# A change to a kernel

A Trainium2 kernel in raw Bass. Each change is traced through the code before it is run; then its result is given, and at the end why.

## The inputs

From the reference program:

~~~python
D_MODEL = 1024
BATCH = 1
SEQ = 512
DEPTH = 4
CHUNK = 64
N_MIXERS = 3
CONV_A_WIDTH = 31
CONV_C_WIDTH = 3
SGU_BLOCK = 128
SGU_HEADS = 8
SGU_WIDTH = 2 * D_MODEL
SGU_GROUP = SGU_WIDTH // SGU_HEADS
D_FF = -(-8 * D_MODEL // (3 * 256)) * 256
D_PLE = 256
ALPHA = (2 * DEPTH) ** 0.25
BETA = (8 * DEPTH) ** -0.25
LN_EPS = 1e-5
N_A = (DEPTH + 2) // 3
N_B = (DEPTH + 1) // 3
N_C = DEPTH // 3
kernel_name = "interleaved_conv_sgu_shortconv_deepnorm_trunk"
_drawn_inputs = setup_inputs
def setup_inputs(seed: int = 0) -> dict:
    key = jax.random.key(seed)
    ks = jax.random.split(key, 32)
    f32 = jnp.float32
    def nrm(k, shape, scale):
        return jax.random.normal(k, shape, f32) * scale
    D, E = D_MODEL, SGU_WIDTH
    return {
        "x": nrm(ks[0], (BATCH, SEQ, D), 1.0),
        "p": nrm(ks[1], (DEPTH, BATCH, SEQ, D_PLE), 1.0),
        "a_w_pw1": nrm(ks[2], (N_A, D, 2 * D), D ** -0.5),
        "a_b_pw1": nrm(ks[3], (N_A, 2 * D), 0.02),
        "a_w_dw": nrm(ks[4], (N_A, CONV_A_WIDTH, D), CONV_A_WIDTH ** -0.5),
        "a_b_dw": nrm(ks[5], (N_A, D), 0.02),
        "a_ln_g": 1.0 + nrm(ks[6], (N_A, D), 0.02),
        "a_ln_b": nrm(ks[7], (N_A, D), 0.02),
        "a_w_pw2": nrm(ks[8], (N_A, D, D), BETA * D ** -0.5),
        "b_w_in": nrm(ks[9], (N_B, D, 2 * E), D ** -0.5),
        "b_b_in": nrm(ks[10], (N_B, 2 * E), 0.02),
        "b_ln_g": 1.0 + nrm(ks[11], (N_B, E), 0.02),
        "b_ln_b": nrm(ks[12], (N_B, E), 0.02),
        "b_w_s": nrm(ks[13], (N_B, SGU_HEADS, SGU_BLOCK, SGU_BLOCK), SGU_BLOCK ** -0.5),
        "b_b_s": 1.0 + nrm(ks[14], (N_B, SGU_HEADS, SGU_BLOCK), 0.02),
        "b_w_out": nrm(ks[15], (N_B, E, D), BETA * E ** -0.5),
        "c_w_in": nrm(ks[16], (N_C, D, 3 * D), D ** -0.5),
        "c_w_conv": nrm(ks[17], (N_C, CONV_C_WIDTH, D), CONV_C_WIDTH ** -0.5),
        "c_w_out": nrm(ks[18], (N_C, D, D), BETA * D ** -0.5),
        "ln1_g": 1.0 + nrm(ks[19], (DEPTH, D), 0.02),
        "ln1_b": nrm(ks[20], (DEPTH, D), 0.02),
        "ln2_g": 1.0 + nrm(ks[21], (DEPTH, D), 0.02),
        "ln2_b": nrm(ks[22], (DEPTH, D), 0.02),
        "ffn_w_gate": nrm(ks[23], (DEPTH, D, D_FF), D ** -0.5),
        "ffn_w_up": nrm(ks[24], (DEPTH, D, D_FF), D ** -0.5),
        "ffn_w_down": nrm(ks[25], (DEPTH, D_FF, D), BETA * D_FF ** -0.5),
        "ple_w_gate": nrm(ks[26], (DEPTH, D, D), D ** -0.5),
        "ple_w_proj": nrm(ks[27], (DEPTH, D_PLE, D), D_PLE ** -0.5),
        "ple_norm_g": 1.0 + nrm(ks[28], (DEPTH, D), 0.02),
    }
def setup_inputs(seed=0):
    import zlib
    import numpy as np
    out = dict(_drawn_inputs(seed))
    spreads = {}
    factors = {'a_b_pw1': 8.0,
     'a_b_dw': 8.0,
     'a_ln_g': 54.896,
     'a_ln_b': 55.532,
     'b_b_in': 8.0,
     'b_ln_g': 64.0,
     'b_ln_b': 64.0,
     'b_b_s': 64.0,
     'ple_norm_g': 3.228,
     'ln1_g': 3.374,
     'ln1_b': 3.429,
     'ln2_g': 3.327,
     'ln2_b': 3.459}
    for name, (base, spread) in spreads.items():
        noise = np.random.default_rng([zlib.crc32(name.encode()), seed]).standard_normal(out[name].shape)
        drawn = base * np.exp(spread * noise) if base else spread * noise
        out[name] = __import__('jax').numpy.asarray(drawn.astype(out[name].dtype))
    for name, factor in factors.items():
        out[name] = (out[name] * factor).astype(out[name].dtype)
    return out
~~~

## The kernel

This version passes the check below. Parts that the changes do not touch are left out, as marked.

~~~python
from contextlib import ExitStack
import concourse.bass as bass
from concourse import mybir
ALU = mybir.AluOpType
ACT = mybir.ActivationFunctionType
F32 = mybir.dt.float32
F32R = mybir.dt.float32r
P = 128
BANK = 512
D_MODEL = 1024
SEQ = 512
DEPTH = 4
CHUNK = 64
X_PIECES = ((0, 1), (1, 1), (2, 2), (4, 2), (6, 2))
TAPS_A = 31
TAPS_C = 3
PHASES = 4
ROWS = P // PHASES
# ... lines 19 to 32 stand in the diff
D_FF = 2816
D_PLE = 256
ALPHA = (2 * DEPTH) ** 0.25
EPS = 1e-5
DT = D_MODEL // P
FT = D_FF // P
ET = SGU_WIDTH // P
TT = SEQ // P
PAD = TAPS_A - 1
UK = 2
RING = 6
TILES = 4
# ... lines 45 to 50 left out
PAIR_UNITS = 2
SPLIT_AT = 2 * PLAIN
WORK = 3
class Group:
    def __init__(self, stage, index, g, unit, units, mark):
        self.stage, self.index, self.g, self.unit, self.units, self.mark = stage, index, g, unit, units, mark
# ... lines 57 to 61 left out
    def end(self):
        return self.mark + self.units - 1 + TILES
class Stage:
    def __init__(self, kind, layer, k_tiles):
        self.kind, self.layer, self.k_tiles = kind, layer, k_tiles
        self.groups = []
        self.src0 = self.gate0 = self.prod0 = self.norm = self.apply = self.out0 = None
def plan():
    stages, freed = [], {}
    at = {"unit": 0, "g": 0, "mark": 0, "x": DT, "gate": 0, "prod": 0, "halves": 0, "apply": 0, "whole": 0, "pair": 0}
    def stage(kind, layer, k_tiles, n_groups, source=DT, skip=None, first=0):
# ... lines 73 to 75 left out
        s.gate0, s.prod0 = at["gate"], at["prod"]
# ... lines 77 to 114 left out
    def write(s, tiles=DT):
        s.out0 = at["x"]
        at["x"] += tiles
    for layer in range(DEPTH):
        width = DT
# ... lines 120 to 127 stand in the diff
            table_g = at["g"]
            freed[table_g] = ("rowsum_saved", 1)
# ... lines 130 to 134 left out
            for q, g in enumerate(s.mix_g):
                freed[g] = ("uf_ready", TILES * (q + 1))
# ... lines 137 to 161 left out
def trunk(nc, ins, out):
    stages, totals, freed = plan()
# ... lines 164 to 167 left out
    with ctx:
        base = [nc.sbuf_base]
# ... lines 170 to 173 left out
        def also(name, words, dt, at):
            return nc.alloc_sbuf_tensor_at(name, [P, words], dt, offset=at)
        raw, raw_at = sb("raw", RING * UK * BANK)
        w_lo = also("w_lo", RING * UK * BANK, F32R, raw_at)
        w_hi, hi_at = sb("w_hi", RING * UK * BANK, F32R)
        w_hi_f32 = also("w_hi_f32", RING * UK * BANK, F32, hi_at)
        xf, _ = sb("xf", DT * SEQ)
        a_hi, a_at = sb("a_hi", DT * SEQ, F32R)
# ... lines 182 to 188 stand in the diff
        tmp, tmp_at = sb("tmp", 6 * SEQ)
        sums_lo = also("sums_lo", 2 * SEQ, F32R, tmp_at + 4 * 4 * SEQ)
        mean, mean_at = sb("mean", SEQ)
        var, _ = sb("var", SEQ)
        mean_var = also("mean_var", 2 * SEQ, F32R, mean_at)
        pair_sums = also("pair_sums", 2 * SEQ, F32, mean_at)
        rstd, rstd_at = sb("rstd", SEQ)
        ysum = also("ysum", SEQ, F32R, rstd_at)
# ... lines 197 to 207 left out
        def tiles(t, m, n=1, width=SEQ):
            return t[:, m * width:(m + n) * width]
        def tile3(t, m, n, width=SEQ):
            return tiles(t, m, n, width).rearrange("p (n s) -> p n s", n=n)
        def many(ap, n):
            return ap.rearrange("p (o w) -> p o w", o=1).broadcast_to([P, n, ap.shape[1]])
        def bank(g, j, n=1):
            b = (g % 2) * TILES + j
            return psum[:, b * BANK:(b + n) * BANK]
# ... lines 217 to 225 left out
            return bank(g, 0, TILES).rearrange("p (h q n s) -> p h q n s", h=2, q=2, n=2)[:, :, q]
        def by_tiles(grp):
# ... lines 228 to 234 stand in the diff
        def by_halves(t, m):
            return tiles(t, m, 2).rearrange("p (n h s) -> p h n s", n=2, h=2)
        def gate_lo(m):
            return (h_hi, DT + m) if m < 6 else (h_lo, DT + m - 6)
        def norm_lo(s, m):
            return gate_lo(m) if s.kind == "ffn_out" else (a_lo, m)
        def normed_tile(s, m):
            return (h_f32, CONV_Y + m) if s.kind == "conv_in" else (xf, m)
# ... lines 243 to 245 left out
        def col(name, vec, m=0):
            c = ROW0[name] + vec * DT + m
            return prm[:, c:c + 1]
        HL = FT
        CONV_AT = 8 * SEQ
        CW = PAD + SEQ + 2
        conv_x = h_f32[:, CONV_AT:CONV_AT + DT * CW].rearrange("p (m s) -> p m s", m=DT)
        CONV_Y = HL + 8
        PROJ, PROJ_SQ = DT, 0
        V_BIAS, ROW_SUM, B_S, W_T, W_S = HL + 10, HL + 14, HL + 16, HL + 18, HL + 20
        def u_tile(f):
            return (8 + f, h_hi, 8 + f) if f < FT - 8 else (HL + 8 + f - (FT - 8), h_lo, 8 + f - (FT - 8))
        p_raw = tile3(a_f32, 2, 2).rearrange("p n s -> p (n s)")
        pt_hi, pt_lo = tiles(a_hi, 4, 2), tiles(a_hi, 6, 2)
# ... lines 260 to 294 stand in the diff
            h, n_v = SEGMENTS[i][1], SEQ // PHASES
            return (0, n_v) if h is None else (h * n_v // 2, n_v // 2)
        def segment_bank(s, i, r):
            return bank(s.taps_g + i % 2, r)[:, 0:segment_span(i)[1]]
        def moves(s, i, groups):
            n, (v0, n_v) = SEGMENTS[i][0], segment_span(i)
            y = by_phase(tiles(h_f32, CONV_Y + QUADS[n]))
            return [(rows(y, r)[:, PHASES - 1 - j, v0:v0 + n_v], rows(segment_bank(s, i, r), j))
                    for r in groups for j in range(PHASES)]
        HIGH, LOW = (2, 3), (0, 1)
        def moved(s, i):
# ... lines 306 to 319 stand in the diff
            hi, lo = (tiles(h_hi, at + 2 * c, 2) for at in (SUM_HI, SUM_LO))
            return hi, lo
        def sum_f32(c):
            return tiles(h_f32, SUM_LO + 2 * c, 2).rearrange("p (n s) -> p n s", n=TILES)
# ... lines 324 to 375 left out
        def hi_freed(u):
            for s in stages:
                if s.kind == "ffn_pairs" and 0 <= u - s.groups[-1].unit - PAIR_UNITS < RING:
                    end = s.groups[-1].unit + PAIR_UNITS
# ... lines 380 to 383 left out
        def sem(name):
            return ctx.enter_context(nc.semaphore(name))
# ... lines 386 to 388 left out
        pe_done = sem("pe_done")
# ... lines 390 to 392 left out
        prod_ready = sem("prod_ready")
# ... lines 394 to 399 left out
        pair_out = sem("pair_out")
# ... lines 401 to 409 left out
        z_ready = sem("z_ready")
        sq_ready = sem("sq_ready")
# ... lines 412 to 427 left out
        half_std = sem("half_std")
        half_norm = sem("half_norm")
# ... lines 430 to 447 stand in the diff
        rms_done = sem("rms_done")
# ... lines 449 to 464 left out
        rowsum_saved = sem("rowsum_saved")
        mix_done = sem("mix_done")
        uf_ready = sem("uf_ready")
# ... lines 468 to 473 left out
        const_ready = sem("const_ready")
# ... lines 475 to 482 left out
        dve_step = sem("dve_step")
# ... lines 484 to 490 stand in the diff
                self.eng, self.s, self.n = eng, s, 0
            def add(self, ins_):
                ins_.then_inc(self.s, 1)
                self.n += 1
# ... lines 495 to 521 left out
        def _(sp):
# ... lines 523 to 528 left out
            def parts_of(s, grp, k0):
                rows, whole = slice(k0, k0 + UK), slice(None)
# ... lines 531 to 553 left out
            def load_rows():
                n_dma = 0
                for name, n in ROW_LIST:
                    ap = ins[name]
                    ap = ap.rearrange("a b n -> (a b n)") if len(ap.shape) == 3 else ap.rearrange("a n -> (a n)")
                    rows = ap.rearrange("(r c) -> r c", c=P)
                    r, end = ROW0[name], ROW0[name] + n * DT
# ... lines 561 to 616 left out
        def _(pe):
# ... lines 618 to 634 left out
            def take_half(g):
                if g >= 2:
                    name, count = freed[g - 2]
# ... lines 638 to 645 left out
            def unit_by_k(s, grp, ku, waits, last=None, between=None):
                slot, by_token = (grp.unit + ku) % RING, s.kind == "sgu_v"
# ... lines 648 to 678 left out
            def unit_by_tile(s, grp, ku, waits):
                slot, by_token = (grp.unit + ku) % RING, s.kind == "sgu_v"
# ... lines 681 to 704 left out
            def centre(s):
                pe.wait_ge(moved_high, moved(s, CENTRE_IN - 1))
                pe.wait_ge(moved_low, moved(s, CENTRE_IN - 1))
                pe.wait_ge(ysum_ready, s.layer // 3 + 1)
                for h in range(2):
# ... lines 710 to 716 stand in the diff
                pe.wait_ge(conv_sums, 4 * (s.layer // 3) + 2 * h + 2)
                pe.matmul(hcol(half_bank(s, h, 1), h), ones[:, :], hcol(tiles(tmp, 4), h), start=True, stop=True)\
# ... lines 719 to 731 stand in the diff
                pe.wait_ge(pe_done, s.groups[-1].end())
                for i, (n, h) in enumerate(SEGMENTS):
                    if i < 2:
                        take_half(s.taps_g + i)
                    else:
                        pe.wait_ge(moved_high, moved(s, i - 2))
# ... lines 738 to 755 stand in the diff
                pe.wait_ge(y_ready, 2 * s.norm + h + 1)
# ... lines 757 to 788 left out
            def half_by_k(s, grp, ku, h, normed=None, between=None):
                slot = (grp.unit + ku) % RING
# ... lines 791 to 805 left out
            def half_by_tile(s, grp, ku, h, signal, normed=None):
                slot = (grp.unit + ku) % RING
# ... lines 808 to 936 left out
            def embed(s):
                name, count = freed[s.groups[0].g - 1]
# ... lines 939 to 1016 left out
        def _(act):
# ... lines 1018 to 1026 left out
            def split(u):
# ... lines 1028 to 1030 left out
                act.copy(hi_u[u % RING], raw_u[u % RING]).then_inc(hi_ready, 1)
            split_end = [0]
            def pair_hi(u):
# ... lines 1034 to 1037 left out
                act.copy(x_hi, raw_u[u % RING][:, HALF:4 * HALF]).then_inc(pair_x_hi, 1)
                act.wait_ge(pair_sums_ready, pair_count(u))
                act.copy(s_hi, sums).then_inc(hi_ready, 1)
                split_end[0] = u + 1
            def split_to(end):
                for u in range(split_end[0], min(end, totals["unit"])):
                    split(u)
                split_end[0] = max(end, split_end[0])
            act.copy(ones_r[:, :], ones[:, :]).then_inc(prm_ready, 1)
            act.wait_ge(first_landed, 32)
            act.copy(hi_u[0][:, 0:BANK], raw_u[0][:, 0:BANK]).then_inc(first_hi, 1)
            for m in range(DT):
                if m == 1:
                    act.wait_ge(raw_landed[0], 32)
                    act.copy(hi_u[0][:, BANK:2 * BANK], raw_u[0][:, BANK:2 * BANK]).then_inc(hi_ready, 1)
# ... lines 1053 to 1056 left out
                act.copy(tiles(h_hi, m), tiles(xf, m)).then_inc(x_hi_ready, 1)
            split_to(RING)
            act.wait_ge(prm_t_done, ROW_TILES)
            act.copy(prm[:, 0:N_ROWS], psum[:, TILES * BANK:TILES * BANK + N_ROWS]).then_inc(prm_ready, 1)
            act.wait_ge(prm_ready, 2)
            def load_silu():
                own.settle()
                own.add(act.activation(small[:, 121:122], ones[:, 0:1], ACT.Silu))
# ... lines 1065 to 1101 stand in the diff
                    .then_inc(centre_saved, 1)
            def conv_squares(s):
                z0 = Z_READY * (s.layer // 3)
                act.wait_ge(z_ready, z0 + 3)
                act.activation(tiles(tmp, 0, TILES), tiles(h_f32, CONV_Y, TILES), ACT.Square).then_inc(sq_ready, 1)
            def conv_square(s, m):
                act.wait_ge(z_ready, Z_READY * (s.layer // 3) + m)
                act.activation(square(m), tiles(h_f32, CONV_Y + m), ACT.Square).then_inc(sq_ready, 1)
            def conv_half_square(s, i):
                m, h = QUADS[SEGMENTS[i][0]], SEGMENTS[i][1]
                act.wait_ge(z_ready, Z_READY * (s.layer // 3) + i + 2)
                act.activation(hcol(square(m), h), hcol(tiles(h_f32, CONV_Y + m), h), ACT.Square).then_inc(sq_ready, 1)
            def embed(s, k):
                act.wait_ge(pt_done, 2 * s.layer + k + 1)
                act.copy(tiles(pt_hi, k), bank(s.groups[0].g + 1, k)).then_inc(pt_hi_ready, 1)
# ... lines 1117 to 1129 left out
            def half_moments(s, h):
# ... lines 1131 to 1133 left out
                act.copy(hcol(mean, h), at).then_inc(half_mean, 1)
# ... lines 1135 to 1156 left out
            def last_group(s):
# ... lines 1158 to 1172 left out
                half_root(s, 1)
                split_more()
# ... lines 1175 to 1193 stand in the diff
                half_root(s, 1)
                for q in range(TILES):
                    half_affine_pair(s, 1, q)
            def hi_of(ready, count, out, tile):
                act.wait_ge(ready, count)
                act.copy(out, tile).then_inc(x_hi_ready, 1)
# ... lines 1200 to 1205 left out
            def plain_hi(s, grp):
                act.wait_ge(prod_ready, s.prod0 + grp.index + 1)
                act.copy(tiles(h_hi, 2 * grp.index, 2), tiles(h_f32, HL + 2 * grp.index, 2)).then_inc(prod_hi, 1)
            def pairs_first(s, p):
                act.wait_ge(pe_done, s.groups[p].end())
                if PAIRS * s.layer + p >= 2:
                    act.wait_ge(pair_prod, PAIRS * s.layer + p - 1)
                act.copy(piece(pair_work(p), 1), piece(bank(s.groups[p].g, 0), 0)).then_inc(pair_first, 1)
            def pairs_gate(s, p):
                act.wait_ge(pair_out, PAIRS * s.layer + p + 1)
                gate = tiles(pair_work(p), 1)
                act.activation(gate, gate, ACT.Silu, scale=-1.0).then_inc(pair_gate, 1)
            def ffn_in(s):
# ... lines 1219 to 1221 left out
                for c in range(TILES):
                    act.wait_ge(token_sums, TILES * s.layer + c + 1)
                    act.copy(token_sum(c)[0], tiles(h_f32, SUM_LO + 2 * c, 2)).then_inc(token_hi, 1)
# ... lines 1225 to 1243 left out
            def hidden_split(s, ku):
                act.wait_ge(pe_done, s.groups[0].mark)
                act.wait_ge(pair_prod, PAIRS * s.layer + 2 * (ku - PLAIN) + 2)
                act.copy(tiles(h_hi, 2 * ku, 2), tiles(h_f32, HL + 2 * ku, 2)).then_inc(hidden_hi, 1)
            def epilogue(s, grp):
                g = grp.g
                if s.kind == "conv_in":
                    for i in range(2):
                        act.wait_ge(pe_done, grp.tile(2 + i))
# ... lines 1253 to 1267 stand in the diff
                        save_centre(s)
                        move(s, CENTRE_IN)
# ... lines 1270 to 1273 left out
                if s.kind == "short_in":
                    act.wait_ge(pe_done, grp.tile(1))
                    act.copy(tiles(tmp, 2 * (g % 2), 2), bank(g, 0, 2)).then_inc(gate_ready, 1)
                if s.kind == "short_gate":
                    act.wait_ge(prod_ready, s.prod0 + grp.index + 1)
                    for m in range(TILES * grp.index, TILES * (grp.index + 1)):
                        act.copy(tiles(a_hi, m), tiles(h_f32, CONV_Y + m)).then_inc(x_hi_ready, 1)
                if s.kind == "sgu_u":
                    for j in range(TILES):
                        f = TILES * grp.index + j
                        act.wait_ge(pe_done, grp.tile(j))
                        ins_ = act.activation(tiles(h_f32, u_tile(f)[0]), bank(g, j), ACT.Gelu_apprx_tanh,
                                              bias=col("b_b_in", f // DT, f % DT))
                        own.add(ins_) if j < TILES - 1 else ins_.then_inc(gelu_u, 1)
# ... lines 1288 to 1299 left out
                if s.kind == "ple_gate":
                    if grp.index == 1:
                        act.wait_ge(upd_ready, DT * s.layer + TILES)
                    if s is stages[-1] and grp.index == 1:
                        act.wait_ge(out_t_done, 1)
                        act.copy(out_sb(*OUT_PARTS[0]), out_psum(*OUT_PARTS[0])).then_inc(out_copied, 1)
# ... lines 1306 to 1365 left out
            for s in stages:
# ... lines 1367 to 1376 left out
                    ffn_in(s) if s.kind == "ffn_in" else ffn_pairs(s)
                    continue
# ... lines 1379 to 1389 stand in the diff
            act.copy(out_sb(*OUT_PARTS[1]), out_psum(*OUT_PARTS[1])).then_inc(out_copied, 1)
            act.wait_ge(out_t_done, 3)
            act.copy(out_sb(*OUT_PARTS[2])[:, 0:2], out_psum(*OUT_PARTS[2], 0, 2)).then_inc(out_last, 1)
        @block.vector
        def _(dve):
            own = Steps(dve, dve_step)
            def lo_of(ready, count, out_lo, x, out_hi):
                dve.wait_ge(ready, count)
                dve.tensor_tensor(out_lo, x, out_hi.bitcast(F32), ALU.subtract).then_inc(x_ready, 1)
# ... lines 1399 to 1436 left out
            def pair_outputs(s, p):
                grp, work = s.groups[p], pair_work(p)
                halves = bank(grp.g, 0, TILES)
                def up_first():
                    dve.wait_ge(pe_done, grp.end())
# ... lines 1442 to 1449 left out
                def gate():
                    dve.tensor_tensor(blocks2(piece(work, 2, 2)), many(piece(work, 3), 2), blocks2(piece(halves, 4, 2)), ALU.add)\
                       .then_inc(pair_out, 1)
                return up_first, up_second, up_last, gate
            def pair_product(s, p):
# ... lines 1455 to 1457 left out
                dve.tensor_tensor(tiles(h_f32, HL + SPLIT_AT + p), tiles(work, 0), tiles(work, 1), ALU.mult).then_inc(pair_prod, 1)
            def first_weight_lo(a, ready, done):
                dve.wait_ge(ready, 1)
                part = slice(a * BANK, (a + 1) * BANK)
                dve.tensor_tensor(lo_u[0][:, part], raw_u[0][:, part], hi_u[0][:, part].bitcast(F32), ALU.subtract)\
                   .then_inc(done, 1)
            for m in range(0, DT, UK):
# ... lines 1465 to 1471 left out
                for i in range(m, m + UK):
# ... lines 1473 to 1475 left out
                    lo_of(x_hi_ready, i + 1, tiles(h_lo, i), tiles(xf, i), tiles(h_hi, i))
            lo_to(RING)
# ... lines 1478 to 1488 stand in the diff
            def conv_bias(s, m):
# ... lines 1490 to 1498 stand in the diff
                for m in range(2):
                    own.add(dve.scalar_tensor_tensor(tiles(tmp, 4 + m), conv_tile(2 + m), conv_bias(s, 2 + m), conv_tile(m),
# ... lines 1501 to 1516 stand in the diff
                dve.scalar_tensor_tensor(y, y, conv_bias(s, m), part(mean[:, :]), ALU.add, ALU.subtract).then_inc(z_ready, 1)
            def conv_sums_of(s):
# ... lines 1519 to 1524 stand in the diff
                place_centred(s, 2)
                place_centred(s, 3)
                wait_moved(s, 2)
                place_centred(s, 4)
                dve.wait_ge(z_ready, z0 + 3)
# ... lines 1530 to 1536 stand in the diff
                own.add(dve.tensor_tensor(sum_z, sum_z, conv_tile(4), ALU.add))
                own.settle(back=1)
                own.add(dve.tensor_tensor(sum_sq, tiles(tmp, 0), tiles(tmp, 1), ALU.add))
# ... lines 1540 to 1558 stand in the diff
                dve.wait_ge(z_ready, Z_READY * c + i + 2)
                own.settle()
                ins_ = dve.tensor_tensor(hcol(tiles(tmp, 5), h), hcol(tiles(tmp, 5), h), hcol(conv_tile(m), h), ALU.add)
                ins_.then_inc(conv_sums, 1) if last else own.add(ins_)
# ... lines 1563 to 1569 stand in the diff
            def conv_norm(s):
# ... lines 1571 to 1593 left out
                for q in range(1, TILES):
# ... lines 1595 to 1604 stand in the diff
                        dve.wait_ge(enter_done, TILES * (s.layer // 3) + 2 * q + 2)
# ... lines 1606 to 1608 left out
                    own.add(dve.scalar_tensor_tensor(z, z, ALPHA, pair_bank(grp.g, q, h), ALU.mult, ALU.add))
# ... lines 1610 to 1625 left out
            def half_centre(s, h):
                dve.wait_ge(centre_kept, 2 * s.norm + h + 1)
                z = tile3h(xf, 0, 4, h)
                dve.tensor_tensor(z, z, many(hcol(mean, h), 4), ALU.subtract).then_inc(z_centred, 1)
# ... lines 1630 to 1651 left out
            def half_sums_of(s, h):
# ... lines 1653 to 1655 left out
                for j in range(TILES if h == 0 else 0):
                    dve.wait_ge(z_pair, 4 * n + 2 * h + j // 2 + 1)
                    own.settle()
                    ins_ = dve.tensor_tensor(t5, t5, hcol(tiles(xf, TILES + j), h), ALU.add)
# ... lines 1660 to 1831 left out
            def gated_input(s, grp):
                gate = tiles(tmp, 2 * (grp.g % 2), 2)
                dve.wait_ge(gate_ready, s.gate0 + grp.index + 1)
                for i in range(2):
                    m = 2 * grp.index + i
                    ins_ = dve.scalar_tensor_tensor(conv_x[:, m, PAD:PAD + SEQ], bank(grp.g, i),
# ... lines 1838 to 1841 left out
            def sum_tokens(s, c):
                x = lambda part, h: tile3h(xf, TILES * part, TILES, h)
                out = sum_f32(c)
                if c == 0:
                    ins_ = dve.tensor_tensor(out, x(0, 0), x(0, 1), ALU.subtract)
                elif c == 1:
                    ins_ = dve.tensor_tensor(out, x(1, 1), x(0, 1), ALU.subtract)
                else:
                    dve.wait_ge(token_sums, TILES * s.layer + c)
                    ins_ = dve.scalar_tensor_tensor(out, sum_f32(c - 1), -1.0, x(c - 2, 0), ALU.mult, ALU.subtract)
# ... lines 1852 to 1904 left out
            def epilogue(s, grp):
# ... lines 1906 to 1910 left out
                if s.kind == "short_in":
                    m0 = 2 * grp.index
                    dve.wait_ge(gate_ready, s.gate0 + grp.index + 1)
                    dve.wait_ge(pe_done, grp.end())
                    dve.tensor_tensor(conv_x[:, m0:m0 + 2, PAD:PAD + SEQ], banks3(g, 2, 2),
                                      three(tiles(tmp, 2 * (g % 2), 2), 2), ALU.mult).then_inc(prod_ready, 1)
                    dve.wait_ge(prod_ready, s.prod0 + grp.index + 1)
                    own.settle()
                    convolve(s, m0, "c_w_conv", 0, 0, TAPS_C, TAPS_C, None)
# ... lines 1920 to 1931 stand in the diff
                        gated_input(s, s.groups[2])
# ... lines 1933 to 1952 stand in the diff
                        conv_sums_of(s)
                        conv_norm(s)
                if s.kind == "short_gate":
                    own.settle()
                    y4 = tiles(h_f32, CONV_Y + TILES * grp.index, 4)
                    dve.wait_ge(pe_done, grp.end())
                    dve.tensor_tensor(y4, y4, bank(g, 0, 4), ALU.mult).then_inc(prod_ready, 1)
                    for m in range(TILES * grp.index, TILES * (grp.index + 1)):
                        lo_of(x_hi_ready, s.out0 + m + 1, tiles(a_lo, m), tiles(h_f32, CONV_Y + m), tiles(a_hi, m))
                if s.kind == "sgu_v":
                    q = grp.index
                    vq = v[:, :, q * BANK:(q + 1) * BANK]
                    if q == 0:
                        dve.wait_ge(sgu_landed, 48)
                        dve.wait_ge(rowsum_done, 1)
                        dve.tensor_scalar(tiles(h_f32, ROW_SUM, 2), bank(s.table_g, 2, 2), float(D_MODEL), None,
                                          ALU.mult).then_inc(rowsum_saved, 1)
                        dve.wait_ge(rowsum_saved, 1)
                    dve.wait_ge(pe_done, grp.end())
# ... lines 1972 to 2087 left out
~~~

## The check

Each version is built for the chip and then run in the instruction-level simulator with its race detector on. The run must end, and the outputs must be finite and agree with the reference within bounds. A version can fail by a data race, a semaphore race, a deadlock, NaN or inf, wrong values, a read of memory that it has not written, or a refusal by the build. The simulator fills memory that was never written with NaN and refuses most reads of bytes that still belong to an earlier tile.

## Change 1, to the kernel above

~~~diff
--- before.py
+++ after.py
@@ -19,14 +19,15 @@
 STEPS = TAPS_A + PHASES - 1
 BLOCKS = TAPS_A + 2 * (PHASES - 1)
 QUADS = (2, 3, 4, 5, 6, 7)
-ACT_BLOCKS = 2
-A_BLOCKS = 3
+A_BLOCKS = 4
 SEGMENTS = ((0, None), (1, None), (2, None), (3, None), (4, 0), (5, 0), (4, 1), (5, 1))
 WHOLE = 4
+VECTOR_MOVES = 2
 CENTRE_IN, CENTRE_AT = 3, 20
-STATS_AT = 18
-Z_READY = 9
-DIAGS_A_UNIT = 6
+STATS_AT = 22
+LAST = len(SEGMENTS) - 1
+Z_READY = 3 + len(SEGMENTS) - 2
+SQ_READY = len(SEGMENTS) - 1
 SGU_BLOCK = 128
 SGU_HEADS = 8
 SGU_WIDTH = 2 * D_MODEL
@@ -120,8 +121,8 @@
         if layer % 3 == 0:
             s = stage("conv_in", layer, DT, 4)
             s.taps_g = at["g"]
-            freed[s.taps_g] = ("z_ready", Z_READY * (layer // 3) + Z_READY - 1)
-            freed[s.taps_g + 1] = ("z_ready", Z_READY * (layer // 3) + Z_READY)
+            for i in (LAST - 1, LAST):
+                freed[s.taps_g + i % 2] = ("moved_low", len(SEGMENTS) * (layer // 3) + i + 1)
             at["g"] += 2
             apply(s)
         elif layer % 3 == 1:
@@ -182,7 +183,6 @@
         a_lo, _ = sb("a_lo", DT * SEQ, F32R)
         rep, _ = sb("rep", ROWS)
         a_f32 = also("a_f32", 2 * DT * SEQ, F32, a_at)
-        a_blocks = also("a_blocks", 2 * DT * SEQ, F32R, a_at)
         h_hi, h_at = sb("h_hi", FT * SEQ, F32R)
         h_lo, _ = sb("h_lo", FT * SEQ, F32R)
         h_f32 = also("h_f32", 2 * FT * SEQ, F32, h_at)
@@ -228,7 +228,7 @@
             return grp.stage.kind in ("ffn_in", "ple_gate") and grp.index == 1
         def half_bank(s, h, i):
             if s.kind == "conv_in":
-                return bank(s.taps_g + h, 2 + i)
+                return bank(s.taps_g + (LAST + 1 + h) % 2, 2 + i)
             return bank(s.groups[-1].tail_g + 1, 2 * h + i)
         def centre_bank(s, h):
             return bank(s.groups[-1].g + 1, 2 * h if s.kind == "mixer_out" and s.layer % 3 == 0 else h)
@@ -260,35 +260,14 @@
         x_in = a_f32[:, 0:TT * D_MODEL]
         v = a_f32[:, 0:TT * SGU_WIDTH].rearrange("p (t e) -> p t e", t=TT)
         SPLIT_LOW = CONV_AT + DT * CW
-        SPLIT_HIGH = (CONV_Y + DT) * SEQ
-        N_LOW = (HL * SEQ - SPLIT_LOW) // CW
-        N_SPLIT = 2 * len(QUADS) - 3
         BLOCK_WORDS = BLOCKS * ROWS
-        H_BLOCKS = (len(QUADS) - A_BLOCKS) * BLOCK_WORDS
-        TAPS_AT = SPLIT_HIGH + (N_SPLIT - N_LOW) * CW - HL * SEQ
-        assert TAPS_AT + 2 * TAPS_A * DT <= HL * SEQ and CW <= 2 * SEQ and CW % PHASES == 0
-        assert 2 * A_BLOCKS * BLOCK_WORDS <= 2 * DT * SEQ and H_BLOCKS + CW <= CONV_AT
-        def conv_split(n, part):
-            slot = 2 * n + part - 1
-            if slot < 0:
-                return mean_var[:, 0:CW]
-            if slot < N_LOW:
-                at = SPLIT_LOW + slot * CW
-                return h_hi[:, at:at + CW]
-            if slot < N_SPLIT:
-                at = SPLIT_HIGH - HL * SEQ + (slot - N_LOW) * CW
-                return h_lo[:, at:at + CW]
-            return (h_hi, h_lo)[part][:, H_BLOCKS:H_BLOCKS + CW]
+        assert CW % PHASES == 0 and A_BLOCKS * BLOCK_WORDS <= 2 * DT * SEQ
+        assert SPLIT_LOW + (len(QUADS) - A_BLOCKS) * BLOCK_WORDS <= HL * SEQ
         def by_phase(ap):
             return ap.rearrange("p (v q) -> p q v", q=PHASES)
-        def phased(ap):
-            return ap.rearrange("p (q v) -> p q v", q=PHASES)
-        def tap_blocks(n, part):
-            t, i = (a_blocks, 2 * n + part) if n < A_BLOCKS else ((h_hi, h_lo)[part], n - A_BLOCKS)
-            return t[:, i * BLOCK_WORDS:(i + 1) * BLOCK_WORDS]
-        def tap_block(n, k, part, count=1):
-            at = (PHASES - 1 + k) * ROWS
-            return tap_blocks(n, part)[:, at:at + count * ROWS]
+        def tap_blocks(n):
+            t, at = (a_f32, n * BLOCK_WORDS) if n < A_BLOCKS else (h_f32, SPLIT_LOW + (n - A_BLOCKS) * BLOCK_WORDS)
+            return t[:, at:at + BLOCK_WORDS]
         def rows(ap, r):
             return ap[r * ROWS:(r + 1) * ROWS]
         def segment_span(i):
@@ -306,14 +285,11 @@
             return len(SEGMENTS) * (s.layer // 3) + i + 1
         def mean_bank(s):
             return bank(s.taps_g, 0, 2).rearrange("p (h s) -> p h s", h=2)[:, :, SEQ // PHASES:SEQ // PHASES + HALF]
-        SQUARES = DT + TILES
         def square(m):
-            return tiles(a_f32, SQUARES + m - TILES)
+            return tiles(h_f32, m - TILES)
         def prm_taps(s):
             c = ROW0["a_w_dw"] + s.layer // 3 * TAPS_A * DT
             return prm[:, c:c + TAPS_A * DT]
-        taps_hi = h_lo[:, TAPS_AT:TAPS_AT + TAPS_A * DT]
-        taps_lo = h_f32[:, HL * SEQ + TAPS_AT + TAPS_A * DT:HL * SEQ + TAPS_AT + 2 * TAPS_A * DT]
         SUM_HI, SUM_LO = SPLIT_AT + 2, SPLIT_AT + 2 + 2 * TILES
         assert SUM_LO + 2 * TILES <= FT
         def token_sum(c):
@@ -430,18 +406,12 @@
         half_hi = sem("half_hi")
         half_affine = sem("half_affine")
         half_lo = sem("half_lo")
-        blocks_ready = sem("blocks_ready")
         blocks_made = sem("blocks_made")
-        taps_hi_ready = sem("taps_hi_ready")
-        taps_lo_ready = sem("taps_lo_ready")
-        conv_hi_ready = sem("conv_hi_ready")
-        conv_lo_ready = sem("conv_lo_ready")
         conv_sums = sem("conv_sums")
         enter_done = sem("enter_done")
         taps_done = sem("taps_done")
         moved_high = sem("moved_high")
         moved_low = sem("moved_low")
-        no_blocks = sem("no_blocks")
         proj_sq = sem("proj_sq")
         proj_freed = sem("proj_freed")
         rms_sums = sem("rms_sums")
@@ -484,7 +454,7 @@
         act_step = sem("act_step")
         by_name = {"prod_ready": prod_ready, "gate_ready": gate_ready, "proj_freed": proj_freed, "gelu_u": gelu_u,
                    "vsum_ready": vsum_ready, "y_ready": y_ready, "z_pair": z_pair, "z_whole": z_whole, "z_ready": z_ready,
-                   "rowsum_saved": rowsum_saved, "uf_ready": uf_ready, "pair_out": pair_out}
+                   "moved_low": moved_low, "rowsum_saved": rowsum_saved, "uf_ready": uf_ready, "pair_out": pair_out}
         block = ctx.enter_context(nc.Block())
         class Steps:
             def __init__(self, eng, s):
@@ -710,7 +680,7 @@
                     last = pe.matmul(mean_bank(s)[:, h], ones_r[:, :], hcol(ysum, h), start=True, stop=True)
                 last.then_inc(centre_done, 1)
             def conv_stats(s, h):
-                pe.wait_ge(moved_high, moved(s, len(SEGMENTS) - 2 + h))
+                pe.wait_ge(moved_high, moved(s, LAST - 1 + h))
                 pe.wait_ge(conv_sums, 4 * (s.layer // 3) + 2 * h + 1)
                 pe.matmul(hcol(half_bank(s, h, 0), h), ones[:, :], hcol(tiles(tmp, 5), h), start=True, stop=True)\
                     .then_inc(half_stats, 1)
@@ -719,13 +689,10 @@
                     .then_inc(half_stats, 1)
             def quad_tap(s, i, e):
                 n, (v0, n_v) = SEGMENTS[i][0], segment_span(i)
-                at = e % PHASES * (CW // PHASES) + e // PHASES + v0
-                for w, x in ((0, 1), (1, 0), (0, 0)):
-                    for r in range(PHASES):
-                        moving = rows(conv_split(n, x), r)[:, at:at + n_v]
-                        block = rows(tap_blocks(n, w), r)[:, e * ROWS:e * ROWS + P]
-                        last = pe.matmul(segment_bank(s, i, r), block, moving, start=(e == 0 and (w, x) == (0, 1)),
-                                         stop=(e == STEPS - 1 and (w, x) == (0, 0)))
+                for r in range(PHASES):
+                    moving = rows(by_phase(conv_x[:, QUADS[n], :]), r)[:, e % PHASES, e // PHASES + v0:e // PHASES + v0 + n_v]
+                    block = rows(tap_blocks(n), r)[:, e * ROWS:e * ROWS + P]
+                    last = pe.matmul(segment_bank(s, i, r), block, moving, start=(e == 0), stop=(e == STEPS - 1))
                 return last
             def conv_taps(s):
                 c = s.layer // 3
@@ -738,18 +705,13 @@
                         pe.wait_ge(moved_low, moved(s, i - 2))
                     if i == CENTRE_IN + 1:
                         pe.wait_ge(centre_saved, c + 1)
-                    pe.wait_ge(conv_lo_ready, len(QUADS) * c + n + 1)
-                    if n < ACT_BLOCKS:
-                        pe.wait_ge(blocks_ready, ACT_BLOCKS * c + n + 1)
-                    else:
-                        pe.wait_ge(blocks_made, (len(QUADS) - ACT_BLOCKS) * c + n - ACT_BLOCKS + 1)
-                    if n >= A_BLOCKS:
-                        pe.wait_ge(no_blocks, c + 1)
+                    pe.wait_ge(prod_ready, s.prod0 + QUADS[n] // 2 + 1)
+                    pe.wait_ge(blocks_made, len(QUADS) * c + n + 1)
                     for e in range(STEPS):
                         last = quad_tap(s, i, e)
                         if i == CENTRE_IN and e == CENTRE_AT:
                             centre(s)
-                        if i == len(SEGMENTS) - 1 and e == STATS_AT:
+                        if i == LAST and e == STATS_AT:
                             conv_stats(s, 0)
                     last.then_inc(taps_done, 1)
             def centre_half(s, h):
@@ -1065,37 +1027,15 @@
             def load_sqrt():
                 own.settle()
                 own.add(act.activation(small[:, 120:121], ones[:, 0:1], ACT.Sqrt))
-            def no_block(t, at, count):
-                return act.activation(t[:, at * ROWS:(at + count) * ROWS].rearrange("p (n s) -> p n s", n=count),
-                                      many(rep[:, :], count), ACT.Copy, scale=0.0)
-            def no_blocks_of(t, n):
-                edge = PHASES - 1
-                no_block(t, 0, edge)
-                for i in range(1, n):
-                    no_block(t, i * BLOCKS - edge, 2 * edge)
-                return no_block(t, n * BLOCKS - edge, edge)
-            def block_tap(s, n, k):
-                c, m = s.layer // 3, QUADS[n]
-                act.activation(tap_block(n, k, 0), rep[:, :], ACT.Copy, scale=col("a_w_dw", c * TAPS_A + k, m))
-                ins_ = act.activation(tap_block(n, k, 1), rep[:, :], ACT.Copy, scale=taps_lo[:, k * DT + m:k * DT + m + 1])
-                if k + 1 == TAPS_A:
-                    ins_.then_inc(blocks_ready, 1)
-            def split_with_blocks(s, u):
-                split_to(u + 1)
-                i = u - s.groups[2].unit
-                if i == 0:
-                    act.wait_ge(taps_lo_ready, s.layer // 3 + 1)
-                    act.wait_ge(const_ready, 4 + PHASES)
-                    no_blocks_of(a_blocks, 2 * A_BLOCKS)
-                for j in range(DIAGS_A_UNIT * i, min(DIAGS_A_UNIT * (i + 1), ACT_BLOCKS * TAPS_A)):
-                    block_tap(s, j // TAPS_A, j % TAPS_A)
-            def conv_hi(s, n):
-                act.copy(phased(conv_split(n, 0)), by_phase(conv_x[:, QUADS[n], :])).then_inc(conv_hi_ready, 1)
             def move(s, i):
                 act.wait_ge(taps_done, moved(s, i))
                 for y, out_of in moves(s, i, HIGH):
                     last = act.copy(y, out_of)
                 last.then_inc(moved_high, 1)
+                if i < VECTOR_MOVES:
+                    for y, out_of in moves(s, i, LOW):
+                        last = act.copy(y, out_of)
+                    last.then_inc(moved_low, 1)
             def save_centre(s):
                 act.wait_ge(centre_done, s.layer // 3 + 1)
                 act.activation(mean[:, :].rearrange("p (h s) -> p h s", h=2), mean_bank(s), ACT.Copy, scale=2.0)\
@@ -1175,19 +1115,19 @@
                 for q in range(TILES):
                     half_affine_pair(s, 1, q)
             def conv_norm(s):
-                for i in (4, 5):
+                for i in range(WHOLE, LAST):
                     move(s, i)
-                    conv_half_square(s, i)
-                move(s, 6)
+                    if i < LAST - 1 or WHOLE == LAST - 1:
+                        conv_half_square(s, i)
                 load_sqrt()
                 half_moments(s, 0)
                 half_root(s, 0)
-                move(s, 7)
+                move(s, LAST)
                 load_silu()
-                conv_half_square(s, 6)
+                conv_half_square(s, LAST - 1)
                 half_affine_pair(s, 0, 0)
                 half_affine_pair(s, 0, 1)
-                conv_half_square(s, 7)
+                conv_half_square(s, LAST)
                 half_affine_pair(s, 0, 2)
                 half_affine_pair(s, 0, 3)
                 half_moments(s, 1)
@@ -1253,15 +1193,8 @@
                         ins_ = act.activation(tiles(tmp, 2 * (g % 2) + i), bank(g, 2 + i), ACT.Sigmoid,
                                               bias=col("a_b_pw1", 2 * (s.layer // 3) + 1, 2 * grp.index + i))
                         own.add(ins_) if i == 0 else ins_.then_inc(gate_ready, 1)
-                    if grp.index == 0:
-                        act.copy(taps_hi, prm_taps(s)).then_inc(taps_hi_ready, 1)
                     if grp.index == 3:
                         act.wait_ge(pe_done, s.groups[-1].end())
-                        no_blocks_of(h_hi, len(QUADS) - A_BLOCKS)
-                        no_blocks_of(h_lo, len(QUADS) - A_BLOCKS).then_inc(no_blocks, 1)
-                        act.wait_ge(prod_ready, s.prod0 + 4)
-                        conv_hi(s, 4)
-                        conv_hi(s, 5)
                         split_more(AHEAD)
                         for i in range(CENTRE_IN):
                             move(s, i)
@@ -1379,11 +1312,7 @@
                 for grp in s.groups:
                     if s.kind == "conv_in" and grp.index > 0:
                         for u in range(split_end[0], grp.unit + grp.units + LEAD):
-                            split_with_blocks(s, u)
-                            if u == s.groups[3].unit + s.groups[3].units + 1:
-                                act.wait_ge(prod_ready, s.prod0 + 3)
-                                for n in range(WHOLE):
-                                    conv_hi(s, n)
+                            split_to(u + 1)
                     split_to(grp.unit + grp.units + LEAD)
                     epilogue(s, grp)
             act.wait_ge(out_t_done, 2)
@@ -1478,11 +1407,6 @@
             dve.wait_ge(prm_ready, 2)
             def three(ap, n):
                 return ap.rearrange("p (n s) -> p n s", n=n)
-            def move_low(s, i):
-                dve.wait_ge(taps_done, moved(s, i))
-                for y, out_of in moves(s, i, LOW):
-                    last = dve.tensor_copy(y, out_of)
-                last.then_inc(moved_low, 1)
             def wait_moved(s, i):
                 dve.wait_ge(moved_high, moved(s, i))
                 dve.wait_ge(moved_low, moved(s, i))
@@ -1490,9 +1414,12 @@
                 return col("a_b_dw", s.layer // 3, m)
             def conv_tile(m, n=1):
                 return tiles(h_f32, CONV_Y + m, n)
+            def move_low(s, i):
+                dve.wait_ge(taps_done, moved(s, i))
+                for y, out_of in moves(s, i, LOW):
+                    last = dve.tensor_copy(y, out_of)
+                last.then_inc(moved_low, 1)
             def centre_sum(s):
-                move_low(s, 0)
-                move_low(s, 1)
                 own.settle()
                 wait_moved(s, 0)
                 wait_moved(s, 1)
@@ -1501,16 +1428,14 @@
                                                      ALU.add, ALU.add))
                 own.settle()
                 dve.tensor_tensor(ysum[:, :], tiles(tmp, 4), tiles(tmp, 5), ALU.add).then_inc(ysum_ready, 1)
-                move_low(s, 2)
             def make_blocks(s, n):
-                if n >= A_BLOCKS:
-                    dve.wait_ge(pe_done, s.groups[-1].end())
-                m = QUADS[n]
-                for part in range(2):
-                    taps = (taps_lo if part else prm_taps(s)).rearrange("p (k m) -> p k m", m=DT)[:, :, m:m + 1]
-                    last = dve.tensor_tensor(three(tap_block(n, 0, part, TAPS_A), TAPS_A), many(rep[:, :], TAPS_A),
-                                             taps.broadcast_to([P, TAPS_A, ROWS]), ALU.mult)
-                last.then_inc(blocks_made, 1)
+                blocks, edge = tap_blocks(n).rearrange("p (k s) -> p k s", k=BLOCKS), PHASES - 1
+                taps = prm_taps(s).rearrange("p (k m) -> p k m", m=DT)[:, :, QUADS[n]:QUADS[n] + 1]
+                dve.wait_ge(const_ready, 4 + PHASES)
+                own.add(dve.memset(blocks[:, 0:edge], 0.0))
+                own.add(dve.memset(blocks[:, BLOCKS - edge:BLOCKS], 0.0))
+                dve.tensor_tensor(blocks[:, edge:edge + TAPS_A], many(rep[:, :], TAPS_A),
+                                  taps.broadcast_to([P, TAPS_A, ROWS]), ALU.mult).then_inc(blocks_made, 1)
             def place_centred(s, m, h=None):
                 part = (lambda ap: ap) if h is None else (lambda ap: hcol(ap, h))
                 y = part(conv_tile(m))
@@ -1519,6 +1444,7 @@
                 c = s.layer // 3
                 z0 = Z_READY * c
                 sum_sq, sum_z, both = tiles(tmp, 4), tiles(tmp, 5), tiles(tmp, 4, 2)
+                move_low(s, 2)
                 dve.wait_ge(centre_saved, c + 1)
                 dve.tensor_tensor(three(conv_tile(0, 2), 2), three(conv_tile(0, 2), 2), many(mean[:, :], 2), ALU.subtract)\
                    .then_inc(z_ready, 1)
@@ -1530,7 +1456,7 @@
                 own.add(dve.tensor_tensor(both, conv_tile(0, 2), conv_tile(2, 2), ALU.add))
                 own.settle()
                 own.add(dve.tensor_tensor(sum_z, sum_sq, sum_z, ALU.add))
-                dve.wait_ge(sq_ready, 7 * c + 1)
+                dve.wait_ge(sq_ready, SQ_READY * c + 1)
                 own.add(dve.tensor_tensor(tiles(tmp, 0, 2), tiles(tmp, 0, 2), tiles(tmp, 2, 2), ALU.add))
                 dve.wait_ge(z_ready, z0 + 4)
                 own.settle(back=1)
@@ -1540,19 +1466,18 @@
                 move_low(s, 3)
                 wait_moved(s, 3)
                 place_centred(s, 5)
-                dve.wait_ge(sq_ready, 7 * c + 2)
+                dve.wait_ge(sq_ready, SQ_READY * c + 2)
                 own.settle()
                 own.add(dve.tensor_tensor(sum_sq, sum_sq, square(4), ALU.add))
                 dve.wait_ge(z_ready, z0 + 5)
                 own.add(dve.tensor_tensor(sum_z, sum_z, conv_tile(5), ALU.add))
-                dve.wait_ge(sq_ready, 7 * c + 3)
+                dve.wait_ge(sq_ready, SQ_READY * c + 3)
                 own.settle(back=1)
                 own.add(dve.tensor_tensor(sum_sq, sum_sq, square(5), ALU.add))
             def move_half(s, i):
-                m, h = QUADS[SEGMENTS[i][0]], SEGMENTS[i][1]
                 move_low(s, i)
                 wait_moved(s, i)
-                place_centred(s, m, h)
+                place_centred(s, QUADS[SEGMENTS[i][0]], SEGMENTS[i][1])
             def add_half(s, i):
                 c, m, h = s.layer // 3, QUADS[SEGMENTS[i][0]], SEGMENTS[i][1]
                 last = i % 2 == 1
@@ -1563,7 +1488,7 @@
             def add_half_square(s, i):
                 c, m, h = s.layer // 3, QUADS[SEGMENTS[i][0]], SEGMENTS[i][1]
                 last = i % 2 == 1
-                dve.wait_ge(sq_ready, 7 * c + i)
+                dve.wait_ge(sq_ready, SQ_READY * c + i)
                 own.settle()
                 ins_ = dve.tensor_tensor(hcol(tiles(tmp, 4), h), hcol(tiles(tmp, 4), h), hcol(square(m), h), ALU.add)
                 ins_.then_inc(conv_sums, 1) if last else own.add(ins_)
@@ -1595,10 +1520,6 @@
                     half_scale(s, 1, q)
                     half_lo_pair(s, 1, q - 1)
                 half_lo_pair(s, 1, 3)
-            def conv_lo(s, n):
-                dve.wait_ge(conv_hi_ready, len(QUADS) * (s.layer // 3) + n + 1)
-                dve.tensor_tensor(phased(conv_split(n, 1)), by_phase(conv_x[:, QUADS[n], :]),
-                                  phased(conv_split(n, 0).bitcast(F32)), ALU.subtract).then_inc(conv_lo_ready, 1)
             def enter_half(s, grp, h):
                 for q in range(2):
                     if h == 0:
@@ -1920,12 +1841,12 @@
                 if s.kind == "conv_in":
                     w = ("a_w_dw", s.layer // 3 * TAPS_A)
                     if grp.index == 0:
-                        dve.wait_ge(taps_hi_ready, s.layer // 3 + 1)
-                        dve.tensor_tensor(taps_lo, prm_taps(s), taps_hi.bitcast(F32), ALU.subtract).then_inc(taps_lo_ready, 1)
                         gated_input(s, s.groups[0])
                         own.settle()
                         ahead = s.groups[3].unit + s.groups[3].units + LEAD
                         convolve(s, 0, *w, 0, 10, TAPS_A, "a_b_dw", lo_end_at=ahead)
+                        make_blocks(s, 0)
+                        make_blocks(s, 1)
                         gated_input(s, s.groups[1])
                         convolve(s, 0, *w, 10, 21, TAPS_A, "a_b_dw", fresh=False, lo_end_at=ahead)
                     if grp.index == 2:
@@ -1933,20 +1854,14 @@
                         ahead = s.groups[3].unit + s.groups[3].units + LEAD
                         lo_more()
                         convolve(s, 0, *w, 21, 24, TAPS_A, "a_b_dw", fresh=False, lo_end_at=ahead)
-                        conv_lo(s, 0)
-                        conv_lo(s, 1)
+                        make_blocks(s, 2)
                         lo_more()
                         convolve(s, 0, *w, 24, TAPS_A, TAPS_A, "a_b_dw", fresh=False, lo_end_at=ahead)
-                        conv_lo(s, 2)
-                        make_blocks(s, 2)
+                        make_blocks(s, 3)
                         gated_input(s, s.groups[3])
-                        conv_lo(s, 3)
-                        make_blocks(s, 3)
-                        conv_lo(s, 4)
-                        conv_lo(s, 5)
                         make_blocks(s, 4)
+                        make_blocks(s, 5)
                         lo_to(ahead)
-                        make_blocks(s, 5)
                         lo_more(AHEAD)
                         centre_sum(s)
                     if grp.index == 3:
~~~

### Trace

1. The hunks, in order.
- Constants: `A_BLOCKS` 3 to 4, `VECTOR_MOVES = 2`, `STATS_AT` 22, `LAST = 7`, `Z_READY = 3+8-2 = 9`, `SQ_READY = 7`.
- `freed` for the two tap bank sets: `z_ready` becomes `moved_low`, counts 7 and 8 (plus 8 for layer 3).
- `a_blocks`, `conv_split`, `phased`, `tap_block`, `taps_hi` and `taps_lo` go; `tap_blocks(n)` becomes one F32 block in `a_f32` or `h_f32`.
- `half_bank` is written through `LAST`; `square(m)` moves to `h_f32` tile m-4.
- Seven semaphores go; `by_name` gains `moved_low`.
- PE: `quad_tap` does one F32 product per row tile, with new waits on `prod_ready` and `blocks_made`.
- ACT: split and block work goes; `move` takes the low rows for i = 0, 1; `conv_norm` becomes a loop.
- DVE: `make_blocks` is rewritten for all six n; `move_low(0)` and `move_low(1)` go, `move_low(2)` moves into `conv_sums_of`; `conv_lo` goes.

2. Constants. 9 and 7 equal the former literals. `(LAST+1+h)%2` is h, so `half_bank` is unchanged. ACT's loop over i = 4, 5, 6 does move and square for 4 and 5 and only the move for 6, as before. `sq_ready` per layer: 1 for four tiles, 2 single squares, 4 halves, total 7. These close.

3. Block space and shape. `BLOCKS` = 31+6 = 37 and `BLOCK_WORDS` = 37*32 = 1184. n = 0..3 fill `a_f32` words 0..4735 of 8192. `CW` = 30+512+2 = 544, so `SPLIT_LOW` = 4096+8*544 = 8448; n = 4, 5 fill 8448..10815, below 11264. The memsets cover blocks 0..2 and 34..36, the product covers 3..33: all 37 are written. For e = 0 the stationary slice is blocks 0..3; for e = 33 it is blocks 33..36. No unwritten word is read.

4. Moving operand. For e = 33: q = 1, v from 8 to 136, and 544/4 = 136, in bounds. For segment 6, `v0` = 0, `n_v` = 64; for segment 7, `v0` = 64, again ending at 136. The old layout used the same q and v. Both operands are F32 in SBUF at partitions 32r and the output is fp32 PSUM; `conv_stats` already multiplies F32 `ones` by F32 `tmp`. Strides slow it only. The four row tiles go to four banks through `segment_bank(s, i, r)`, so the PSUM page's warning about different row tiles in one bank does not apply. The first product of each bank has `start=(e == 0)`. Legal; full fp32 replaces the three-product approximation, so the values do not worsen.

5. Is `conv_x` ready for PE? Waits are `prod0 + QUADS[n]//2 + 1`: tiles 2, 3 wait for 2; 4, 5 for 3; 6, 7 for 4. `gated_input` of group k writes tiles 2k and 2k+1, so count k+1 covers them. The writes of the pad columns are in lines left out. The removed `conv_hi` read every column after a `prod_ready` wait, which shows they are filled, though its counts were 3 and 4 where tiles 2, 3 now wait for 2. PE also waits for all conv_in groups and for `blocks_made` of tile n, which DVE signals in program order around the gated inputs. For n = 0, the block is made before `gated_input(s.groups[1])`, but the `prod_ready` wait covers that case.

6. Are the blocks ready? `make_blocks` runs in order 0, 1, then 2, 3, 4, 5, and PE waits for `6*c + n + 1`: 1 to 6. The count matches. The two memsets carry only `own` steps, but the product after them on the same strict FIFO queue carries `blocks_made`, and they write disjoint columns. `rep` is covered by the `const_ready` wait.

7. Does an early block overwrite live data? In layer 0, `x_in` occupies `a_f32` 0..4095 and is read by PE before group 0's matmuls end, since `xf` feeds `x_hi`. DVE reaches `make_blocks(s, 0)` only after `gated_input` of group 0, which consumes its banks. In layer 3, `pt_hi`, `pt_lo` and `p_raw` belong to the previous ple stage, ahead of conv_in on PE. The conv_in input cannot lie in `a`: the old ACT code zeroed `a_blocks` while groups 2 and 3 had yet to read it. Blocks 4 and 5 lie above x tiles 0..7 and above `conv_x`, so the removed `pe_done` wait is not needed for them.

8. Squares. `square(4)`..`square(7)` are `h_f32` tiles 0..3, which hold conv_in's high input. ACT waits `pe_done` of `s.groups[-1].end()` in the index 3 epilogue before any square, so PE has finished reading. `conv_x` starts at tile 8, so taps still running are not touched. DVE adds after `sq_ready`. No clash.

9. Does `moved_low` now have a semaphore race? ACT raises it to 1 and 2, DVE from 3 on. `centre_sum` has DVE wait for both `wait_moved(s, 0)` and `wait_moved(s, 1)`, hence `moved_low` at least 2, before `move_low(s, 2)`. In layer 3 ACT first waits for `taps_done` above 8, after PE has passed the layer 0 counts that its mixer needed. Each level has one possible incrementer, so this closes.

10. Does moving `move_low(2)` make a cycle? PE at segment 3, e = 20, calls `centre`, waiting for `moved_low` 3 and `ysum_ready`. DVE finishes `centre_sum` once ACT has moved 0 and 1, then does `move_low(2)` after `taps_done` 3, before waiting for `centre_saved`. PE finishes segment 2 needing only moves of segment 0. ACT does `move(2)` and then waits for `centre_done`. Lines 1906 to 1910 between the two DVE places are left out, but DVE has already run `lo_to(ahead)`. No cycle is seen.

11. The weaker `freed` count. `z_ready` implied both high and low moves; `moved_low` 7 or 8 implies only DVE's. Can PE overwrite banks 2, 3 while ACT still copies rows 2, 3? For set `taps_g`, `conv_stats(s, 0)` waits for `moved_high` 7 inside segment 7, before mixer_out. For `taps_g + 1`, `conv_stats(s, 1)` waits for 8. Its call lies in lines left out, but ACT's `move(s, LAST)` also precedes `half_affine_pair(s, 0, 0)` on its FIFO queue, and the mixer's normalized input depends on that. The low reads are covered by the count itself. Closed on the printed order.

12. Tap bank reuse within the stage: segment 2 waits for both moves of segment 0, now both by ACT; each semaphore sits on the last copy of its set. `mean` is written only by `save_centre`, and the old split there is gone. The waits on removed semaphores visibly go with their increments, including `taps_lo_ready`, `no_blocks` and `conv_hi_ready`.

13. Weighing. No printed fault remains. The riskiest new access is mixer_out's write of the second tap bank set after only `moved_low` 8; `moved_high` in `conv_stats` and ACT's order after `move(s, LAST)` close it. Next is PE's direct read of the pads, whose writer is not printed. The forecast is that the version passes.

Verdict before the run: it passes the check (chance of passing: 82 in 100).

### Result

The version passed the check. It also gave the right result on a Trainium2 chip.

## Why change 1 passed

A near version failed with a data race:

~~~text
RaceCondition: Single-core race (core 0)
READ(rep_56) without proper synchronization with prior op WRITE(rep_56) which is Pool instruction #13, but this READ is only synchronized with Pool instructions through #8.
Prior Instruction I-1430 :  PL TensorScalarAffineSelect out=[dt.float32@rep_56_set:[[32, 128], [1, 32]]] in=[R[Pool_val_1065353216_1431], dt.float32@rep_56_set:[[32, 128], [1, 32]]] base=-96 pattern=[[-1, 32]] channel_multiplier=1 compare_op=AluOpType.not_equal fill_value=nan  update:S[const_ready]++1
[cut]
~~~

From that version to this one:

~~~diff
--- before.py
+++ after.py
@@ -1432,4 +1432,5 @@
                 blocks, edge = tap_blocks(n).rearrange("p (k s) -> p k s", k=BLOCKS), PHASES - 1
                 taps = prm_taps(s).rearrange("p (k m) -> p k m", m=DT)[:, :, QUADS[n]:QUADS[n] + 1]
+                dve.wait_ge(const_ready, 4 + PHASES)
                 own.add(dve.memset(blocks[:, 0:edge], 0.0))
                 own.add(dve.memset(blocks[:, BLOCKS - edge:BLOCKS], 0.0))
~~~

The easiest break is the constant `rep`. Pool writes it, and the new `make_blocks` reads it on the vector engine through `many(rep[:, :], TAPS_A)`. The rule from the code and message is that this read needs a semaphore wait covering Pool's last write.

In the kernel before the change `make_blocks` had no such wait of its own. ACT did `act.wait_ge(const_ready, 4 + PHASES)` in `split_with_blocks`, ahead of `conv_hi`. `conv_lo` then waited on `conv_hi_ready` before the first `make_blocks(s, 2)`. That chain ordered the vector engine behind Pool. The change deletes the chain and calls `make_blocks(s, 0)` early, right after the first `convolve` part.

The new `dve.wait_ge(const_ready, 4 + PHASES)`, value 8, replaces it. It stands before both memsets and the multiply.

The near version lacks only this line. Its message names a Pool `TensorScalarAffineSelect` on `rep_56`, with `base=-96` and `update:S[const_ready]++1`, as Pool instruction #13. The read was ordered only through #8. The reader is cut off; it is likely the multiply in `make_blocks`, the vector read that the added line guards.

The tap blocks themselves are ordered by `blocks_made`, waited for as `len(QUADS) * c + n + 1`, and the moving operand by `prod_ready`.

The trace in hindsight. The forecast was right. Step 6 holds the deciding line, "`rep` is covered by the `const_ready` wait", but does not note that the old chain through ACT was removed.

False parts:
- Step 1, "Seven semaphores go": six go.
- Step 4, "For segment 6, `v0` = 0": segment 6 is `(4, 1)`, so `v0` = 64. Segments 4 and 5 have 0. The bound of 136 still holds.
- Step 12, "`mean` is written only by `save_centre`": `half_moments` also does `act.copy(hcol(mean, h), at)`.

Steps 5, 10 and 11 rested partly on left-out lines: the pads, the first lines of the vector epilogue and the second `conv_stats` call. The simulator pass found no race or deadlock there; the separate chip run was also right.

To carry over. When a change deletes a chain of waits and moves a reader of a constant earlier, check which wait used to order that reader behind the constant's last write, and that the reader's own engine now has one with the full count, or another chain of waits that orders it behind that write.
